# A change to a kernel

A Trainium2 kernel in raw Bass. Each change is traced through the code before it is run; then its result is given, and at the end why.

## The inputs

From the reference program:

~~~python
D_MODEL = 1024
BATCH = 1
SEQ = 128
DEPTH = 1
DEC_BATCH = 1
DEC_SEQ = 1024
PAST_LEN = 128
GRID_W = 64
CHUNK = 128
A_GROUPS = 4
A_GROUP_DIM = 128
A_WIDTH = A_GROUPS * A_GROUP_DIM
MLA_HEADS = 4
QK_NOPE = 128
QK_ROPE = 64
ROPE_DIM = QK_ROPE
V_DIM = 128
Q_RANK = 384
KV_RANK = 256
B_WIDTH = MLA_HEADS * V_DIM
Q_BLOCK = 128
ROPE_THETA = 10000.0
IN_COLS = 2 * A_WIDTH + Q_RANK + KV_RANK + ROPE_DIM
SPLITS = (A_WIDTH, 2 * A_WIDTH, 2 * A_WIDTH + Q_RANK, 2 * A_WIDTH + Q_RANK + KV_RANK)
MIX_WIDTH = A_WIDTH + B_WIDTH
N_KEYS = 128
N_EXPERTS = N_KEYS * N_KEYS
PEER_HEADS = 8
PEER_HALF = 128
PEER_QDIM = 2 * PEER_HALF
PEER_TOPK = 16
PEER_BLOCK = 128
ALPHA = (2.0 * DEPTH) ** 0.25
BETA = (8.0 * DEPTH) ** -0.25
EPS = 1e-6
kernel_name = "hybrid_diffusion_chunkmlp_mla_peer_step"
_drawn_inputs = setup_inputs
def setup_inputs(seed: int = 0) -> dict:
    key = jax.random.key(seed)
    ks = jax.random.split(key, 32)
    f32 = jnp.float32
    nrm = lambda k, shape, s: jax.random.normal(k, shape, f32) * s
    L, D = DEPTH, D_MODEL
    return {
        "x_prompt": nrm(ks[0], (BATCH, SEQ, D), 1.0),
        "x_sample": nrm(ks[1], (DEC_BATCH, DEC_SEQ, D), 1.0),
        "cache_ckv": nrm(ks[2], (DEC_BATCH, L, PAST_LEN, KV_RANK), 1.0),
        "cache_krope": nrm(ks[3], (DEC_BATCH, L, PAST_LEN, ROPE_DIM), 1.0),
        "c": nrm(ks[4], (DEC_BATCH, D), 1.0),
        "c_ctx": nrm(ks[5], (D,), 1.0),
        "w_mod": nrm(ks[6], (L, D, 6 * D), D ** -0.5),
        "b_mod": nrm(ks[7], (L, 6 * D), 0.01),
        "w_in": nrm(ks[8], (L, D, IN_COLS), D ** -0.5),
        "w_s": nrm(ks[9], (L, A_GROUPS, CHUNK, CHUNK), CHUNK ** -0.5),
        "b_s": 1.0 + nrm(ks[10], (L, A_GROUPS, CHUNK), 0.01),
        "g_q": 1.0 + nrm(ks[11], (L, Q_RANK), 0.01),
        "w_qb": nrm(ks[12], (L, Q_RANK, MLA_HEADS * (QK_NOPE + QK_ROPE)), Q_RANK ** -0.5),
        "g_kv": 1.0 + nrm(ks[13], (L, KV_RANK), 0.01),
        "w_kvb": nrm(ks[14], (L, KV_RANK, MLA_HEADS * (QK_NOPE + V_DIM)), KV_RANK ** -0.5),
        "w_o": nrm(ks[15], (L, MIX_WIDTH, D), BETA * MIX_WIDTH ** -0.5),
        "ln1_g": 1.0 + nrm(ks[16], (L, D), 0.01),
        "ln1_b": nrm(ks[17], (L, D), 0.01),
        "w_pq": nrm(ks[18], (L, D, PEER_HEADS * PEER_QDIM), D ** -0.5),
        "sub_keys": nrm(ks[19], (L, PEER_HEADS, 2, N_KEYS, PEER_HALF), PEER_HALF ** -0.5),
        "u_tab": nrm(ks[20], (L, N_EXPERTS, D), D ** -0.5),
        "v_tab": nrm(ks[21], (L, N_EXPERTS, D), BETA),
        "ln2_g": 1.0 + nrm(ks[22], (L, D), 0.01),
        "ln2_b": nrm(ks[23], (L, D), 0.01),
    }
def setup_inputs(seed=0):
    import zlib
    import numpy as np
    out = dict(_drawn_inputs(seed))
    spreads = {}
    factors = {'cache_ckv': 4.936,
     'cache_krope': 6.761,
     'b_s': 6.266,
     'g_q': 8.0,
     'g_kv': 5.393,
     'ln2_g': 5.634,
     'ln2_b': 5.816}
    for name, (base, spread) in spreads.items():
        noise = np.random.default_rng([zlib.crc32(name.encode()), seed]).standard_normal(out[name].shape)
        drawn = base * np.exp(spread * noise) if base else spread * noise
        out[name] = __import__('jax').numpy.asarray(drawn.astype(out[name].dtype))
    for name, factor in factors.items():
        out[name] = (out[name] * factor).astype(out[name].dtype)
    return out
~~~

## The kernel

This version passes the check below. Parts that the changes do not touch are left out, as marked.

~~~python
import itertools
import math
from contextlib import ExitStack
import numpy as np
import concourse.bass as bass
from concourse import mybir
F32 = mybir.dt.float32
F32R = mybir.dt.float32r
BF16 = mybir.dt.bfloat16
U32 = mybir.dt.uint32
ALU = mybir.AluOpType
ACT = mybir.ActivationFunctionType
AX = mybir.AxisListType
P = 128
D = 1024
DK = D // P
SEQ, DEC, PAST = 128, 1024, 128
T = SEQ + DEC
NT = T // P
G, GD = 4, 128
AW = G * GD
H, NOPE, ROPE, VD = 4, 128, 64, 128
# ... lines 23 to 26 left out
KT = NT + 1
NKS = (KT - 1) * P
CW = 384
SCALE = 1.0 / math.sqrt(NOPE + ROPE)
PH, NKEY, TOPK = 8, 128, 16
HS = 2 * PH
PAIRS = PH * TOPK
NE = NKEY * NKEY
# ... lines 35 to 42 left out
U = 8
SW = D + 2 * P
STILES = (6, 7, 8)
DENSE = ((3, 4, 5), (0, 1, 2))
LAST = NT - 1
NS = len(STILES)
ND = len(DENSE)
GRID = NE * CW
ZW = 1536
# ... lines 52 to 67 left out
        self.eng, self.sem, self.n = eng, sem, 0
# ... lines 69 to 76 left out
        self.eng, self.sem, self.n = eng, sem, 0
# ... lines 78 to 81 left out
def build(nc, a):
    es = ExitStack()
    used = set()
    def sb(stack, name, shape, dt=F32):
        return stack.enter_context(nc.sbuf_tensor(name, shape, dt))
    def sem(name):
        assert name not in used
        used.add(name)
        return es.enter_context(nc.semaphore(name))
# ... lines 91 to 97 stand in the diff
        modc = sb(es, "modc", [P, 6 * DK, 2])
        sp1 = sb(es, "sp1", [P, 2, DK, 2])
        silu = sb(es, "silu", [P, DK, 2])
        slots = sb(es, "slots", [P, NT, SW])
        carry = sb(es, "carry", [P, 2 * D])
        work = sb(es, "work", [P, 2 * DK * 512])
        first_in = [sem(f"f_{n}") for n in ("u0", "u1", "v0", "v1")]
        with ExitStack() as mid:
            big = sb(mid, "big", [P, KT * H * P * 2])
# ... lines 107 to 109 left out
            mixer_inputs(nc, a, sb, sem, PS, ident, modc, sp1, silu, slots, carry, work, big, krT, kT, vv, g_dram)
            placed = [sem(f"g_placed{d}") for d in range(len(DMA_TILES))]
            lists_of = middle(nc, a, sb, sem, PS, ident, modc, sp1, silu, slots, carry, work, first_in, big, krT, kT, vv, x1_dram, gate_dram, g_dram, placed)
        experts(nc, a, sb, sem, PS, slots, carry, work, first_in, lists_of, x1_dram, g_dram, gate_dram, placed)
def cells_of(g_dram, i):
    return g_dram[1][:, :] if i in DENSE[1] else g_dram[0][:, :, :, :].rearrange("c p k (t o) -> (c p k t) o", o=1)
def place(pool, slots, g_dram, placed, d, h, first=0, last=TOPK):
# ... lines 117 to 125 left out
def mixer_inputs(nc, a, sb, sem, PS, ident, modc, sp1, silu, slots, carry, work, big, krT, kT, vv, g_dram):
    with ExitStack() as c:
# ... lines 128 to 157 left out
        sd = sb(c, "sd", [P, G + 2])
        rs = sb(c, "rs", [P, G + 2])
        NJ, NM = 2 * DK, 4
        free = work[:, 4352:7424]
        sel = sb(c, "sel_a", [3, 2])
        flat = slots[:, :, :].rearrange("p n c -> p (n c)")
        wm = [tile[:, k * DK * 512:(k + 1) * DK * 512] for tile in (big, flat) for k in range(2)]
# ... lines 165 to 176 stand in the diff
        xl, x1l, rl = sem("a_x"), sem("a_xone"), sem("a_rot")
        h_ready, z_ready = sem("a_h"), sem("a_z")
        gelu_u, gelu_v, sq_q, sq_kv, sd_ready = (sem(f"a_{n}") for n in ("gu", "gv", "sqq", "sqkv", "sd"))
        chain, var_ready, v_std, lat_ready, gate_ready, mixed = (sem(f"a_{n}") for n in (
            "chain", "var", "vstd", "lat", "gate", "mixed"))
# ... lines 182 to 186 left out
        with nc.Block() as block:
            @block.sync
            def _(sp):
                sp.dma_start(cond[:, :, :], a["cond"]).then_inc(cl, 16)
                sp.dma_start(mrow[2:3, :, :], a["b_mod"]).then_inc(cl, 16)
                for ch in range(NM):
                    sp.dma_start(wm[ch], a["w_mod"][ch, :, :]).then_inc(ml[ch], 16)
                sp.dma_start(xt[:, :, :], a["xT"][0, :, :, :]).then_inc(xl, 16)
# ... lines 195 to 200 stand in the diff
                for dst, src in ((b_s, "b_s"), (g_q, "g_q"), (g_kv, "g_kv")):
                    sp.dma_start(dst[:, :], a[src]).then_inc(wl, 16)
                for dst, src in ((w_s, "w_s"), (w_qn, "w_qn"), (w_qr, "w_qr")):
                    sp.dma_start(dst[:, :, :], a[src]).then_inc(wl, 16)
# ... lines 205 to 214 left out
            def _(pool):
                pool.memset(ident[:, :], 0.0).then_inc(id0, 1)
                pool.wait_ge(id0, 1)
                pool.affine_select(out=ident[:, :], in_=ident[:, :], compare_op=ALU.not_equal, fill=1.0,
                                   base=0, pattern=[[-1, P]], channel_multiplier=1).then_inc(id1, 1)
                pool.wait_ge(id1, 1)
                pool.wait_ge(mod_ready, 1)
                pool.memset(krT[ROPE:P, 0, :], 0.0).then_inc(zero_set, 1)
                pool.wait_ge(zero_set, 1)
                pool.memset(krT[0:ROPE, 1, :], 0.0).then_inc(zero_set, 1)
# ... lines 225 to 227 left out
                for b in range(NZ):
                    if b >= 4:
                        pool.wait_ge(zeroed[b % 4], b // 4 * 16)
                    at = b * P * ZW
                    pool.dma_start(g_dram[1][at:at + P * ZW, :].rearrange("(p c) o -> p (c o)", p=P),
                                   zero).then_inc(zeroed[b % 4], 16)
                for b in range(P // TB):
                    for part in range(4):
                        pool.wait_ge(zeroed[part], (NZ // 4 + b) * 16)
                        ks = slice(part * NKEY // 4, (part + 1) * NKEY // 4)
                        pool.dma_start(g_dram[0][ZB + b, :, ks, :].rearrange("p k t -> p (k t)"),
                                       zero[:, 0:NKEY // 4 * TB]).then_inc(zeroed[part], 16)
                for k in range(4):
                    pool.wait_ge(zeroed[k], (NZ // 4 + P // TB) * 16)
            def rotate(dve, out, ps, heads):
                for half in range(2):
                    for part in range(heads):
                        o = out[:, part * ROPE:(part + 1) * ROPE].rearrange("p (a b f) -> p a b f", a=2, b=2)
# ... lines 246 to 249 left out
            def dve_tile(dve, i, m):
                ch = Count(dve, chain)
# ... lines 252 to 339 left out
            def act_tile(act, i, slot, first=False, last=False, end=False):
# ... lines 341 to 350 left out
                key = 0 if first else i * P + P
# ... lines 352 to 361 left out
                act.activation(vv[:, row, :], PS[6][:, :], ACT.Copy).then_inc(v_ev, 1)
                act.wait_ge(tra, i + 1)
                act.activation(flat[:, bass.ds(i * SW, 4 * P)].rearrange("p (g t) -> p g t", g=G), PS[5][:, :].rearrange("p (g t) -> p g t", g=G),
                               ACT.Copy).then_inc(ao_ev, 1)
                act.wait_ge(trq, i + 1)
                act.activation(flat[:, bass.ds(i * SW + D, 2 * P)].rearrange("p (h t) -> p h t", h=2), PS[7][:, 0:2 * P].rearrange("p (h t) -> p h t", h=2),
                               ACT.Copy).then_inc(qr_ev, 1)
            @block.scalar
            def _(act):
# ... lines 371 to 375 left out
                mod_h(act, 1, 1, 1, src=hT1)
                act.wait_ge(k_mm, 1)
                act.activation(kT[:, :, P:2 * P], PS[7][:, :].rearrange("p (h t) -> p h t", h=H),
# ... lines 379 to 384 stand in the diff
                act.dma_start(a["new_ckv"], ckv[:, :]).then_inc(stored, 16)
# ... lines 386 to 459 left out
            def _(pe):
# ... lines 461 to 463 left out
                def columns(ch):
                    pe.wait_ge(m_row, ch + 1)
                    for k in range(4):
                        at = 8 * ch + 2 * k
# ... lines 468 to 470 left out
                for ch in range(NM):
                    pe.wait_ge(ml[ch], 16)
# ... lines 473 to 475 left out
                    mm.then_inc(m_used, 1)
                    if ch:
                        columns(ch - 1)
                columns(NM - 1)
                pe.wait_ge(kl, 48)
# ... lines 481 to 486 stand in the diff
                finish(pe, 0)
# ... lines 488 to 495 left out
def middle(nc, a, sb, sem, PS, ident, modc, sp1, silu, slots, carry, work, first_in, big, krT, kT, vv, x1_dram, gate_dram, g_dram, placed):
    NH = NT * H
    NSLOT = NH + 8
    CAND = PAIRS + 8
# ... lines 500 to 506 stand in the diff
        if n <= H:
            if n < H:
                number("mod", 2 * n)
            if n:
                number("use", 2 * n - 1)
                if not 2 <= 2 * n - 1 < 6:
                    number("use2", 2 * n - 1)
            if n < H:
                number("mod", 2 * n + 1)
# ... lines 516 to 547 stand in the diff
        return n + b if n < H else H + 3 * (n - H) + b
    def width(n, b):
# ... lines 550 to 556 stand in the diff
        bo = sb(c, "bo", [P, H, P])
# ... lines 558 to 570 left out
        mv = sb(c, "mv1", [P, 2])
# ... lines 572 to 578 stand in the diff
        itb = sb(c, "itb", [P, HS, TOPK], BF16)
# ... lines 580 to 584 left out
        key = sb(c, "key", [P, HS, TOPK, TOPK], BF16)
        eq = sb(c, "eq", [P, HS, TOPK, TOPK], BF16)
# ... lines 587 to 599 left out
        flat = big[:, :]
# ... lines 601 to 609 left out
        NU, BU, UD = P // U, TB // U, 3
# ... lines 611 to 619 left out
        wr_in = [sem(f"b_wr{k}") for k in range(2)]
        free = [sem(f"b_free{k}") for k in range(2)]
        w_mm, const_in, x1_out, gate_out = (sem(f"b_{n}") for n in ("wmm", "const", "x1out", "gateout"))
        row_in, x_in = ([sem(f"b_{n}{k}") for k in range(2)] for n in ("rowin", "xin"))
        s_ready, m_part, m_max, b_ready, e_ev, r_sum, r_ready, t_ready, t_ev, av_ready, n_ready, bo_ev = (
            sem(f"b_{n}") for n in ("s", "mp", "mm", "b", "e", "rsum", "r", "t", "tev", "av", "n", "bo"))
        k_ready, sel_ready, sp_ready = (sem(f"b_{n}") for n in ("k16", "sel", "sp"))
        xa, ve_ready, sd_ready, x1_ready, chain = (sem(f"b_{n}") for n in ("xa", "ve", "sd", "x1", "chain"))
# ... lines 628 to 630 left out
        def emptied(*key):
            w = W[key]
            return free[w % 2], w // 2 + 1
        with nc.Block() as block:
            @block.sync
            def _(sp):
                def load(*key):
# ... lines 638 to 645 stand in the diff
                        sp.wait_ge(w_mm, W["turn", i - 2, 1] + 1)
                    sp.dma_start(xt[:, i % 2, :], a["x"][i * P:(i + 1) * P, :]).then_inc(x_in[i % 2], 16)
                for n in range(NSLOT):
                    i, h = divmod(n, H)
                    if n < H:
                        for k in range(2):
                            load("mod", 2 * n + k)
                            if 2 * n + k >= 2:
                                sp.wait_ge(w_mm, W[("use2" if ("use2", 2 * n + k - 2) in W else "use"), 2 * n + k - 2] + 1)
                            sp.dma_start(mrow[2:3, k, :], a["b_row"][2 * n + k:2 * n + k + 1, :]).then_inc(row_in[k], 16)
# ... lines 656 to 674 stand in the diff
                            load_x(i + 1)
                    if n == H:
                        for ch in (6, 7):
                            sp.wait_ge(*emptied("use", ch))
# ... lines 679 to 685 stand in the diff
                    sp.dma_start(work[:, (2 + k) * D:(3 + k) * D], a["v"][k, :, :]).then_inc(first_in[2 + k], 16)
                for b in range(len(ONE_HOT) * P // TB):
                    sp.wait_ge(st_ev, 2 * BU * (b + 1))
                    sp.dma_start(g_dram[0][AT + b, :, :, :], stage[:, b % 2, :, :]).then_inc(st_out[b % 2], 16)
# ... lines 690 to 709 left out
            def _(pe):
                def bank(*key):
                    w = W[key]
                    if w >= 2:
                        pe.wait_ge(free[w % 2], w // 2)
                    return PS[6 + w % 2]
                def weights(*key):
                    at = WEIGHTS.index(key)
                    pe.wait_ge(wr_in[at % 2], (at // 2 + 1) * 16)
                    return wr[:, at % 2, :]
                def mod(ch):
# ... lines 721 to 743 left out
                def mix(i, half):
                    if half == 0:
                        pe.wait_ge(bo_ev, H * (i + 1))
                    w, ps = weights("mix", i, half), bank("mix", i, half)
                    for k in range(DK):
                        left = slots[:, i, k * P:(k + 1) * P] if k < G else bo[:, k - G, :]
                        mm = pe.matmul(ps[:, :], left, w[:, k * 512:(k + 1) * 512], start=(k == 0), stop=(k == DK - 1))
                    mm.then_inc(w_mm, 1)
                def turn(i, half):
                    ps = bank("turn", i, half)
                    pe.wait_ge(x1_ready, i + 1)
                    for k in range(4):
                        at = (4 * half + k) * P
                        mm = pe.transpose(ps[:, k * P:(k + 1) * P], xt[:, i % 2, at:at + P], ident[:, :])
                    mm.then_inc(w_mm, 1)
                def back(i, half):
                    ps = bank("back", i, half)
                    for k in range(4):
# ... lines 762 to 786 stand in the diff
                    key0 = P if i else 0
                    for b in range(groups(n)):
# ... lines 789 to 792 left out
                        pe.matmul(PS[b][:, 0:w], slots[:, i, (G + h) * P:(G + h + 1) * P], kT[:, h, ks],
                                  start=True, stop=False)
                        at = DK * P + (h // 2) * P
                        pe.matmul(PS[b][:, 0:w], slots[:, i, at:at + P], krT[:, h % 2, ks],
                                  start=False, stop=True).then_inc(s_ready, 1)
                def turned(n, first, last):
                    for b in range(first, min(last, groups(n) if n < NH else 1)):
# ... lines 800 to 802 left out
                        if n and b == 0:
                            pe.wait_ge(n_ready, n)
# ... lines 805 to 823 left out
                def turn_ids(d):
                    for w in range(2):
                        at = DK * P + w * P
# ... lines 827 to 841 left out
                for n in range(NSLOT):
# ... lines 843 to 851 left out
                    if n <= H:
                        if n < H:
                            mod(2 * n)
# ... lines 855 to 858 left out
                        if n < H:
                            mod(2 * n + 1)
# ... lines 861 to 892 stand in the diff
                            turn_ids(d)
# ... lines 894 to 898 left out
            def _(act):
                def bank(*key):
                    w = W[key]
                    act.wait_ge(w_mm, w + 1)
                    return PS[6 + w % 2], free[w % 2]
                def row(ch):
                    ps, f = bank("mod", ch)
                    if ch >= 2:
                        last = W["use2", ch - 2] if ("use2", ch - 2) in W else W["use", ch - 2]
                        act.wait_ge(w_mm, last + 1)
                    act.activation(mrow[0:2, ch % 2, :], ps[0:2, :], ACT.Copy).then_inc(f, 1)
                def use(ch):
                    ps, f = bank("use", ch)
                    if 2 <= ch < 6:
                        act.activation(modc[:, 3 * DK + 4 * (ch - 2):3 * DK + 4 * (ch - 1), :],
                                       ps[:, 0:8].rearrange("p (k m) -> p k m", k=4), ACT.Copy).then_inc(f, 1)
# ... lines 915 to 917 left out
                    act.activation(to[0][:, sl], ps[:, :], ACT.Copy).then_inc(f, 1)
                    ps, f = bank("use2", ch)
                    act.activation(to[1][:, sl], ps[:, :], ACT.Copy).then_inc(f, 1)
                def modulate(i, half):
                    m = 1 if i else 0
                    ps, f = bank("turn", i, half)
                    if i == 0:
                        act.wait_ge(sp_ready, 1)
                    for k in range(4):
                        kk = 4 * half + k
                        ins = act.activation(slots[:, i, kk * P:(kk + 1) * P], ps[:, k * P:(k + 1) * P], ACT.Identity,
                                             bias=modc[:, 3 * DK + kk, m:m + 1], scale=sp1[:, 1, kk, m:m + 1])
                    ins.then_inc(f, 1)
# ... lines 931 to 944 stand in the diff
                        act.wait_ge(listed, 4 * (i - 1) + g + 1)
                    act.activation(s[:, 4 * g:4 * g + 4, :], ps[:, :].rearrange("p (l k) -> p l k", l=4),
                                   ACT.Copy).then_inc(f, 1)
                def spread(i, g):
                    n = 4 * i + g
                    act.wait_ge(key_in, n + 1)
                    if n == 0:
                        act.wait_ge(gate_out, 32)
                    if i:
                        act.wait_ge(decoded, i)
                    sl = slice(4 * g, 4 * g + 4)
                    act.activation(key[:, sl, :, :], itb[:, sl, :].rearrange("p l (k o) -> p l k o", o=1).to_broadcast(
                        [P, 4, TOPK, TOPK]), ACT.Copy).then_inc(key_out, 1)
                def exps(i):
                    act.wait_ge(e_in, i + 1)
                    act.activation(ex[:, :, :], fs[:, :, :], ACT.Exp).then_inc(e_out, 1)
# ... lines 961 to 992 left out
                def staged(n):
# ... lines 994 to 996 left out
                    for e in range(2):
                        f = 2 * n + e
                        act.wait_ge(sc_mm, f + 1)
                        at = (n % BU) * U + e * (U // 2)
                        act.activation(stage[:, b % 2, :, at:at + U // 2],
                                       PS[f % 4][:, :].rearrange("p (t i) -> p i t", t=U // 2),
                                       ACT.Copy).then_inc(st_ev, 1)
                def weighted(n):
# ... lines 1005 to 1008 left out
                    for k in range(UD, U):
                        ins = act.activation(cb[:, n % 2, k, :], e2[:, n % 2, k, :], ACT.Copy,
# ... lines 1011 to 1015 left out
                for n in range(NSLOT):
# ... lines 1017 to 1034 stand in the diff
                        norm(n)
                    if n <= H:
                        if n < H:
                            row(2 * n)
                        if n:
                            use(2 * n - 1)
# ... lines 1041 to 1063 stand in the diff
                    for x in slot_units[n]:
                        weighted(x)
# ... lines 1066 to 1069 left out
            def _(dve):
                ch = Chain(dve, chain)
# ... lines 1072 to 1086 left out
                def total(n):
# ... lines 1088 to 1090 left out
                    if n >= 2:
                        dve.wait_ge(n_ready, n - 1)
                    dve.reciprocal(ri[:, n % 2:n % 2 + 1], sm[:, :]).then_inc(r_ready, 1)
                    dve.wait_ge(r_ready, n + 1)
# ... lines 1095 to 1101 stand in the diff
                            dve.wait_ge(*emptied("use2", ch_))
                        dve.tensor_scalar(sp1[:, 1, :, :], modc[:, 4 * DK:5 * DK, :], 1.0, None,
                                          ALU.add).then_inc(sp_ready, 1)
                    for half in range(2):
                        w = W["mix", i, half]
                        dve.wait_ge(w_mm, w + 1)
                        sl = slice(half * 512, (half + 1) * 512)
                        dve.tensor_tensor(r[:, sl], gate[:, sl], PS[6 + w % 2][:, :], ALU.mult).then_inc(free[w % 2], 1)
                    for half in range(2):
                        w = W["mix", i, half]
                        dve.wait_ge(*emptied("mix", i, half))
# ... lines 1113 to 1127 left out
                def lists(i, g):
                    sl4 = range(4 * g, 4 * g + 4)
                    dve.wait_ge(*emptied("score", i, g))
                    if i and g == 0:
                        dve.wait_ge(key_out, 4 * i)
                    for half in range(2):
                        sl = slice(half * 8, half * 8 + 8)
                        for l in sl4:
                            ins = dve.max(top[:, l, sl], s[:, l, :])
                        ch.step(ins)
                        for l in sl4:
                            ins = dve.max_index(ti[:, l, sl], top[:, l, sl], s[:, l, :])
                        if half == 0:
                            ch.step(ins)
                            for l in sl4:
                                ins = dve.match_replace(s[:, l, :], top[:, l, sl], s[:, l, :], LOW)
                            ch.step(ins)
                    ins.then_inc(listed, 1)
                    dve.wait_ge(listed, 4 * i + g + 1)
                    dve.tensor_copy(itb[:, 4 * g:4 * g + 4, :], ti[:, 4 * g:4 * g + 4, :]).then_inc(key_in, 1)
                    pair = top[:, 4 * g:4 * g + 4, :].rearrange("p (h w) k -> p h w k", w=2)
                    dve.tensor_tensor(
                        cand[:, :, 0:PAIRS].rearrange("p h (a b) -> p h a b", b=TOPK),
                        pair[:, :, 0, 0:8].rearrange("p h (a o) -> p h a o", o=1).to_broadcast([P, 2, 8, TOPK]),
                        pair[:, :, 1, :].rearrange("p h (o b) -> p h o b", o=1).to_broadcast([P, 2, 8, TOPK]),
                        ALU.add)
                    ch.step(dve.tensor_tensor(cand[:, :, PAIRS:CAND], pair[:, :, 0, 8:TOPK],
                                              pair[:, :, 1, 0:1].to_broadcast([P, 2, 8]), ALU.add))
                    if i and g == 0:
                        dve.wait_ge(e_out, i)
                    for half in range(2):
                        sl = slice(half * 8, half * 8 + 8)
                        for h in range(2):
                            ins = dve.max(fs[:, 2 * g + h, sl], cand[:, h, :])
                        ch.step(ins)
                        for h in range(2):
                            ins = dve.max_index(fp[:, 2 * g + h, sl], fs[:, 2 * g + h, sl], cand[:, h, :])
                        ch.step(ins)
                        if half == 0:
                            for h in range(2):
                                ins = dve.match_replace(cand[:, h, :], fs[:, 2 * g + h, sl], cand[:, h, :], LOW)
                            ch.step(ins)
                def decode(i):
# ... lines 1171 to 1231 left out
                def one_hot(n):
# ... lines 1233 to 1236 left out
                    at = idxb[:, d, :, x * U:(x + 1) * U]
# ... lines 1238 to 1249 left out
                for n in range(NSLOT):
                    i, h = divmod(n, H)
                    if n < NH:
                        total(n)
                    if n + 1 < NH:
# ... lines 1255 to 1266 stand in the diff
                dve.wait_ge(const, 1)
# ... lines 1268 to 1272 left out
def experts(nc, a, sb, sem, PS, slots, carry, work, first_in, lists_of, x1_dram, g_dram, gate_dram, placed):
# ... lines 1274 to 1282 left out
    PIECES = {1 + 5 * x: divmod(x, 3) for x in range(3 * H + 4)}
# ... lines 1284 to 1290 left out
    with ExitStack() as c:
# ... lines 1292 to 1307 left out
        key = gate_0[:, :].bitcast(BF16).rearrange("p (l k s) -> p l k s", k=TOPK, s=TOPK)
# ... lines 1309 to 1331 left out
        ve = sb(c, "ve2", [P, 1])
        sd = sb(c, "sd2", [P, 1])
# ... lines 1334 to 1342 left out
        ROWS = ((ln_g, a["ln2_g"]), (ln_b, a["ln2_b"]), (gate_0[:, :], gate_dram[0, :, :]),
# ... lines 1344 to 1354 left out
        h_r, h_l, u_r, u_l, v_r, v_l = (sem(f"f_{n}") for n in ("hr", "hl", "ur", "ul", "vr", "vl"))
        a_mm, a_ev, c_f, c_r, c_l, v_mm, acc_read = (sem(f"f_{n}") for n in (
# ... lines 1357 to 1364 stand in the diff
            def _(sp):
                def load_x1(n):
                    if n:
                        sp.wait_ge(x1_used, n)
                    sp.dma_start(x1_of(n), x1_dram[NORM[n] * P:(NORM[n] + 1) * P, :]).then_inc(x1_in, 16)
                def store_y(n):
                    sp.wait_ge(y_ready, n + 1)
# ... lines 1372 to 1381 left out
                for g in range(GT):
# ... lines 1383 to 1406 left out
                    if NEt - 30 <= g < NEt - 10 and g % 5 == 0:
                        if g == NEt - 13:
                            sp.wait_ge(placed[3], PAIRS * 16)
                        dst, src = ROWS[(g - NEt + 30) // 5]
# ... lines 1411 to 1500 left out
            def gelu_pair(act, b):
                act.wait_ge(u_dot, 2 * b + 2)
                at = slice(2 * b % 8, 2 * b % 8 + 2)
# ... lines 1504 to 1508 left out
            def _(act):
# ... lines 1510 to 1518 left out
                def spread(half):
                    act.wait_ge(key_in, H * LAST + 2 * half + 2)
                    if half:
                        act.wait_ge(decoded, LAST + 1)
                    act.activation(key[:, :, :, :],
                                   itb[:, 8 * half:8 * half + 8, :].rearrange("p l (k o) -> p l k o", o=1).to_broadcast(
                                       [P, 8, TOPK, TOPK]), ACT.Copy).then_inc(key_out, 1)
                def exps():
                    act.wait_ge(e_in, LAST + 1)
                    act.activation(fs[:, :, :], fs[:, :, :], ACT.Exp).then_inc(e_out, 1)
                split_h(0)
                for g in range(-3, GT):
# ... lines 1531 to 1558 left out
                    if g - 1 in PIECES:
                        part, piece = PIECES[g - 1]
# ... lines 1561 to 1574 left out
            def _(dve):
# ... lines 1576 to 1740 left out
                for g in range(-3, GT):
# ... lines 1742 to 1763 left out
                    if g in PIECES:
                        part, piece = PIECES[g]
# ... lines 1766 to 1805 left out
def kernel(x_prompt, x_sample, cache_ckv, cache_krope, c, c_ctx, w_mod, b_mod, w_in, w_s, b_s,
# ... lines 1807 to 1826 left out
    arrays = {
# ... lines 1828 to 1839 left out
        "w_qn": rows(wqb[:, :, :NOPE].reshape(QR, -1), QK),
        "w_qr": rows(wqb[:, :, NOPE:].reshape(QR, -1), QK),
        "w_kn": rows(wkvb[:, :, :NOPE].reshape(KVR, -1), KK),
        "w_v": rows(wkvb[:, :, NOPE:].reshape(KVR, -1), KK),
        "cckT": rows(n["cache_ckv"][0, 0].T, KK),
        "ckrT": n["cache_krope"][0, 0].T,
        "rot": table,
# ... lines 1847 to 1853 stand in the diff
        "v": n["v_tab"][0].reshape(NE // P, P, D),
# ... lines 1855 to 1870 left out
~~~

## The check

Each version is built for the chip and then run in the instruction-level simulator with its race detector on. The run must end, and the outputs must be finite and agree with the reference within bounds. A version can fail by a data race, a semaphore race, a deadlock, NaN or inf, wrong values, a read of memory that it has not written, or a refusal by the build. The simulator fills memory that was never written with NaN and refuses most reads of bytes that still belong to an earlier tile.

## Change 1, to the kernel above

~~~diff
--- before.py
+++ after.py
@@ -91,7 +91,8 @@
     with es:
         x1_dram = nc.dram_tensor("x1_scratch", [T, D], F32, kind="Internal").ap()
         g_dram = [nc.dram_tensor("g_blocks", [CB, P, NKEY, TB], F32, kind="Internal").ap(),
-                  nc.dram_tensor("g_cells", [GRID, 1], F32, kind="Internal").ap()]
+                  nc.dram_tensor("g_cells", [GRID, 1], F32, kind="Internal").ap(),
+                  nc.dram_tensor("keys_scratch", [4, P, DK * 512], F32, kind="Internal").ap()]
         gate_dram = nc.dram_tensor("gate_scratch", [2, P, D], F32, kind="Internal").ap()
         PS = [es.enter_context(nc.psum_tensor(f"bank{b}", [P, 512], F32)) for b in range(8)]
         ident = sb(es, "ident", [P, P])
@@ -165,12 +166,19 @@
         hT1 = free[:, 0:D].rearrange("p (k t) -> p k t", k=DK)
         mrow = free[0:3, D:3 * D].rearrange("p (c d) -> p c d", c=NM)
         hs = [hT[:, :, :], hT1]
+        NPIECE = 8
+        piece = [flat[:, 8192:10240], big[:, 6144:8192]]
+        piece = [x.rearrange("p (l d) -> p l d", l=4) for x in piece]
+        folded = [flat[:, b * 2048:(b + 1) * 2048] for b in range(2)]
+        sub = big[:, 8192:10240].rearrange("p (l k) -> p l k", l=HS)
+        fold_out, fold_first = [None, sem("a_fold")], (16, 0)
         zero = free[:, D:D + ZW]
         junk = free[:, D + ZW:D + ZW + QR]
         zeroed = [sem(f"a_zero{k}") for k in range(4)]
         zero_set = sem("a_zset")
         cl, wl = sem("a_small"), sem("a_weights")
         ml = [sem(f"a_m{k}") for k in range(NM)]
+        fold_out[0] = ml[3]
         kl, zl = sem("a_kv"), [sem(f"a_in{n}") for n in range(len(Z))]
         silu_ready, m_used, m_row, m_cols, m_made, mod_ready, sel_ready, id0, id1 = (sem(f"a_{n}") for n in (
             "silu", "mused", "mrow", "mcols", "mmade", "mod", "sel", "id0", "id1"))
@@ -195,6 +203,11 @@
                 sp.dma_start(hT1, a["xT"][1, :, :, :]).then_inc(x1l, 16)
                 for dst, src in ((w_kn, "w_kn"), (cckT, "cckT"), (w_v, "w_v")):
                     sp.dma_start(dst[:, :, :], a[src]).then_inc(kl, 16)
+                sp.wait_ge(m_used, 2)
+                for p in range(2):
+                    sp.dma_start(piece[p], a["w_pqT"][p, :, :].rearrange("p (l d) -> p l d", l=4)).then_inc(ml[p], 16)
+                sp.wait_ge(m_used, 3)
+                sp.dma_start(sub[:, :, :], a["sub"]).then_inc(ml[2], 16)
                 for n, (at, w) in enumerate(Z):
                     sp.dma_start(w_in[:, :, at:at + w], a["w_in"][:, :, at:at + w]).then_inc(zl[n], 16)
                 sp.dma_start(rot[:, :, :], a["rot"][0, :, :, :]).then_inc(rl, 16)
@@ -379,6 +392,23 @@
                                ACT.Copy).then_inc(k_ev, 1)
                 act.wait_ge(v_mm, 1)
                 act.activation(vv[:, 1, :], PS[6][:, :], ACT.Copy).then_inc(v_ev, 1)
+                for b in range(4 * NPIECE):
+                    p, k = divmod(b, 4)
+                    act.wait_ge(m_used, NM + b + 1)
+                    if k == 0 and p >= 2:
+                        act.wait_ge(fold_out[p % 2], fold_first[p % 2] + p // 2 * 16)
+                    act.activation(folded[p % 2][:, k * 512:(k + 1) * 512], PS[b % 4][:, :],
+                                   ACT.Copy).then_inc(m_row, 1)
+                    if k == 3:
+                        act.wait_ge(m_row, NM + b + 1)
+                        g, half = divmod(p, 2)
+                        act.dma_start(g_dram[2][g, :, half * 2048:(half + 1) * 2048], folded[p % 2]).then_inc(
+                            fold_out[p % 2], 16)
+                        if p + 2 < NPIECE:
+                            act.dma_start(piece[p % 2], a["w_pqT"][p + 2, :, :].rearrange(
+                                "p (l d) -> p l d", l=4)).then_inc(ml[p % 2], 16)
+                for k in range(2):
+                    act.wait_ge(fold_out[k], fold_first[k] + NPIECE // 2 * 16)
                 act_gelu(act, 0)
                 act_tile(act, 0, 0, first=True)
                 act.wait_ge(lat_ready, 1)
@@ -481,6 +511,17 @@
                 pe.wait_ge(mod_ready, 1)
                 keys(pe, cckT)
                 values(pe, cckT)
+                pe.wait_ge(ml[2], 32)
+                for p in range(NPIECE):
+                    pe.wait_ge(ml[p % 2], (p // 2 + 2) * 16)
+                    for k in range(4):
+                        b = 4 * p + k
+                        pe.wait_ge(m_row, max(NM, NM + b - 3))
+                        for l in range(4):
+                            mm = pe.matmul(PS[b % 4][:, l * NKEY:(l + 1) * NKEY], piece[p % 2][:, l, k * P:(k + 1) * P],
+                                           sub[:, 4 * (p // 2) + l, :], start=True, stop=True)
+                        mm.then_inc(m_used, 1)
+                pe.wait_ge(m_row, NM + 4 * NPIECE)
                 project(pe, 0, 0, first=True)
                 project(pe, 1, 1)
                 pe.wait_ge(wl, nw * 16)
@@ -500,7 +541,7 @@
     W, WEIGHTS = {}, []
     def number(*key):
         W[key] = len(W)
-        if key[0] in ("mod", "mix", "query"):
+        if key[0] in ("mod", "mix", "score"):
             WEIGHTS.append(key)
     for n in range(NSLOT):
         i, h = divmod(n, H)
@@ -516,32 +557,24 @@
                 number("use", 2 * n)
                 if not 2 <= 2 * n < 6:
                     number("use2", 2 * n)
-        if h == 0:
-            if 0 <= i - 2 < NT:
-                number("score", i - 2, 1)
-            if 0 <= i - 1 < NT:
-                number("mix", i - 1, 0)
-                number("mix", i - 1, 1)
+        if h == 0 and 0 <= i - 1 < NT:
+            number("mix", i - 1, 0)
+            number("mix", i - 1, 1)
         if h == 1 and 0 <= i - 2 < NT:
-            number("query", i - 2, 2)
+            number("score", i - 2, 2)
         if h == 2:
-            if 0 <= i - 2 < NT:
-                number("score", i - 2, 2)
             if 0 <= i - 1 < NT:
                 number("turn", i - 1, 0)
                 number("turn", i - 1, 1)
             if 0 <= i - 2 < NT:
-                number("query", i - 2, 3)
+                number("score", i - 2, 3)
         if h == 3:
-            if 0 <= i - 2 < NT:
-                number("score", i - 2, 3)
             if i - 2 in STILES:
                 number("back", i - 2, 0)
                 number("back", i - 2, 1)
             if 0 <= i - 1 < NT:
-                number("query", i - 1, 0)
-                number("query", i - 1, 1)
                 number("score", i - 1, 0)
+                number("score", i - 1, 1)
     def groups(n):
         return 1 if n < H else 3
     def grp(n, b):
@@ -550,7 +583,6 @@
         return P if n < H else CW
     with ExitStack() as c:
         wr = work[:, :].rearrange("p (b c) -> p b c", b=2)
-        sub = sb(c, "sub", [P, HS, NKEY])
         pr = sb(c, "pr", [P, NKS])
         prT = sb(c, "prT", [P, NKS])
         on = sb(c, "on", [P, VD])
@@ -572,7 +604,6 @@
         ve = sb(c, "ve1", [P, 1])
         sd = sb(c, "sd1", [P, 1])
         rs = sb(c, "rs1", [P, 1])
-        qs = sb(c, "qs", [P, 2, 4, P])
         s = carry[:, :].rearrange("p (l k) -> p l k", l=HS)
         top = sb(c, "top", [P, HS, TOPK])
         ti = sb(c, "ti", [P, HS, TOPK], U32)
@@ -638,8 +669,8 @@
                     at = WEIGHTS.index(key)
                     if at >= 2:
                         sp.wait_ge(w_mm, W[WEIGHTS[at - 2]] + 1)
-                    name = {"mod": "w_mod2", "mix": "w_o", "query": "w_pq"}[key[0]]
-                    sp.dma_start(wr[:, at % 2, :], a[name][key[-1], :, :]).then_inc(wr_in[at % 2], 16)
+                    src = {"mod": a["w_mod2"], "mix": a["w_o"], "score": g_dram[2]}[key[0]]
+                    sp.dma_start(wr[:, at % 2, :], src[key[-1], :, :]).then_inc(wr_in[at % 2], 16)
                 def load_x(i):
                     if i >= 2:
                         sp.wait_ge(x1_out, (i - 1) * 16)
@@ -656,19 +687,18 @@
                     if n == 0:
                         for dst, src in ((ln_g, "ln1_g"), (ln_b, "ln1_b")):
                             sp.dma_start(dst[:, :], a[src]).then_inc(const_in, 16)
-                        sp.dma_start(sub[:, :, :], a["sub"]).then_inc(const_in, 16)
                         load_x(0)
                         load_x(1)
                     if h == 0 and 0 <= i - 1 < NT:
                         load("mix", i - 1, 0)
                         load("mix", i - 1, 1)
                     if h == 1 and 0 <= i - 2 < NT:
-                        load("query", i - 2, 2)
+                        load("score", i - 2, 2)
                     if h == 2 and 0 <= i - 2 < NT:
-                        load("query", i - 2, 3)
+                        load("score", i - 2, 3)
                     if h == 3 and 0 <= i - 1 < NT:
-                        load("query", i - 1, 0)
-                        load("query", i - 1, 1)
+                        load("score", i - 1, 0)
+                        load("score", i - 1, 1)
                         sp.wait_ge(x1_ready, i)
                         sp.dma_start(x1_dram[(i - 1) * P:i * P, :], xt[:, (i - 1) % 2, :]).then_inc(x1_out, 16)
                         if i + 1 < NT:
@@ -679,7 +709,7 @@
                             sp.wait_ge(*emptied("use2", ch))
                         for m in range(2):
                             sp.dma_start(gate_dram[m, :, :], gl[:, m, :]).then_inc(gate_out, 16)
-                sp.wait_ge(w_mm, W["query", LAST, 3] + 1)
+                sp.wait_ge(w_mm, W["score", LAST, 3] + 1)
                 for k in range(2):
                     sp.dma_start(work[:, k * D:(k + 1) * D].rearrange("p (k c) -> p k c", k=DK),
                                  a["u"][k, :, :, :]).then_inc(first_in[k], 16)
@@ -762,25 +792,14 @@
                         at = (4 * half + k) * P
                         mm = pe.transpose(ps[:, k * P:(k + 1) * P], slots[:, i, at:at + P], ident[:, :])
                     mm.then_inc(w_mm, 1)
-                def query(i, g):
+                def score(i, g):
                     if g == 0:
                         pe.wait_ge(*emptied("turn", i, 0))
                         pe.wait_ge(*emptied("turn", i, 1))
-                    w, ps = weights("query", i, g), bank("query", i, g)
-                    for l in range(4):
-                        for k in range(DK):
-                            at = (l * DK + k) * P
-                            mm = pe.matmul(ps[:, l * P:(l + 1) * P], w[:, at:at + P], slots[:, i, k * P:(k + 1) * P],
-                                           start=(k == 0), stop=(k == DK - 1))
-                    mm.then_inc(w_mm, 1)
-                def score(i, g):
-                    ps = bank("score", i, g)
-                    pe.wait_ge(*emptied("query", i, g))
-                    if i == 0 and g == 0:
-                        pe.wait_ge(const_in, 48)
-                    for l in range(4):
-                        mm = pe.matmul(ps[:, l * NKEY:(l + 1) * NKEY], qs[:, g % 2, l, :], sub[:, 4 * g + l, :],
-                                       start=True, stop=True)
+                    w, ps = weights("score", i, g), bank("score", i, g)
+                    for k in range(DK):
+                        mm = pe.matmul(ps[:, :], slots[:, i, k * P:(k + 1) * P], w[:, k * 512:(k + 1) * 512],
+                                       start=(k == 0), stop=(k == DK - 1))
                     mm.then_inc(w_mm, 1)
                 def dots(n):
                     i, h = divmod(n, H)
@@ -861,32 +880,24 @@
                             use(2 * n)
                             if not 2 <= 2 * n < 6:
                                 second(2 * n)
-                    if h == 0:
-                        if 0 <= i - 2 < NT:
-                            score(i - 2, 1)
-                        if 0 <= i - 1 < NT:
-                            mix(i - 1, 0)
-                            mix(i - 1, 1)
+                    if h == 0 and 0 <= i - 1 < NT:
+                        mix(i - 1, 0)
+                        mix(i - 1, 1)
                     if h == 1 and 0 <= i - 2 < NT:
-                        query(i - 2, 2)
+                        score(i - 2, 2)
                     if h == 2:
-                        if 0 <= i - 2 < NT:
-                            score(i - 2, 2)
                         if 0 <= i - 1 < NT:
                             turn(i - 1, 0)
                             turn(i - 1, 1)
                         if 0 <= i - 2 < NT:
-                            query(i - 2, 3)
+                            score(i - 2, 3)
                     if h == 3:
-                        if 0 <= i - 2 < NT:
-                            score(i - 2, 3)
                         if i - 2 in STILES:
                             back(i - 2, 0)
                             back(i - 2, 1)
                         if 0 <= i - 1 < NT:
-                            query(i - 1, 0)
-                            query(i - 1, 1)
                             score(i - 1, 0)
+                            score(i - 1, 1)
                     if n == NH + 2:
                         pe.wait_ge(routed, max(ONE_HOT) + 1)
                         for d in range(len(ONE_HOT)):
@@ -931,14 +942,6 @@
                 def back(i, half):
                     ps, f = bank("back", i, half)
                     act.activation(slots[:, i, half * 512:(half + 1) * 512], ps[:, :], ACT.Copy).then_inc(f, 1)
-                def query(i, g):
-                    ps, f = bank("query", i, g)
-                    n = 4 * i + g
-                    if n >= 2:
-                        p = ("score", (n - 2) // 4, (n - 2) % 4)
-                        act.wait_ge(w_mm, W[p] + 1)
-                    act.activation(qs[:, g % 2, :, :], ps[:, :].rearrange("p (l t) -> p l t", l=4),
-                                   ACT.Copy).then_inc(f, 1)
                 def score(i, g):
                     ps, f = bank("score", i, g)
                     if i:
@@ -1017,18 +1020,15 @@
                     i, h = divmod(n, H)
                     if n <= NH:
                         turned(n)
-                    if 0 <= n - 2 * H - 1 < LAST * H:
-                        spread(*divmod(n - 2 * H - 1, H))
-                    if h == 0 and i >= 3:
-                        exps(i - 3)
+                    if 0 <= n - 2 * H < LAST * H:
+                        spread(*divmod(n - 2 * H, H))
+                    if h == 3 and 0 <= i - 2 < LAST:
+                        exps(i - 2)
                     if h == 1 and 0 <= i - 1 < NT:
                         root(i - 1)
-                    if h == 2:
-                        if 0 <= i - 2 < NT:
-                            score(i - 2, 2)
-                        if 0 <= i - 1 < NT:
-                            modulate(i - 1, 0)
-                            modulate(i - 1, 1)
+                    if h == 2 and 0 <= i - 1 < NT:
+                        modulate(i - 1, 0)
+                        modulate(i - 1, 1)
                     if n + 1 < NH:
                         exp(n + 1)
                     if n < NH:
@@ -1041,23 +1041,17 @@
                         if n < H:
                             row(2 * n + 1)
                             use(2 * n)
-                    if h == 0 and 0 <= i - 2 < NT:
-                        score(i - 2, 1)
                     if h == 1 and 0 <= i - 2 < NT:
-                        query(i - 2, 2)
+                        score(i - 2, 2)
                     if h == 2 and 0 <= i - 2 < NT:
-                        query(i - 2, 3)
+                        score(i - 2, 3)
                     if h == 3:
-                        if 0 <= i - 2 < NT:
-                            score(i - 2, 3)
                         if i - 2 in STILES:
                             back(i - 2, 0)
                             back(i - 2, 1)
                         if 0 <= i - 1 < NT:
-                            query(i - 1, 0)
-                        if 0 <= i - 1 < NT:
-                            query(i - 1, 1)
                             score(i - 1, 0)
+                            score(i - 1, 1)
                     if n == NH + 2:
                         for d in range(len(ONE_HOT)):
                             ids_row(d)
@@ -1095,7 +1089,7 @@
                 def residual_in(i):
                     gate = gate_s[:, :] if i else gate_p
                     if i == 0:
-                        dve.wait_ge(const_in, 48)
+                        dve.wait_ge(const_in, 32)
                         for ch_ in range(6):
                             dve.wait_ge(*emptied("use", ch_))
                         for ch_ in range(2):
@@ -1255,12 +1249,12 @@
                         highest(n + 1)
                     if h == 1 and 0 <= i - 1 < NT:
                         residual_out(i - 1)
-                    if h == 0 and i >= 3:
-                        decode(i - 3)
+                    if h == 3 and 0 <= i - 2 < LAST:
+                        decode(i - 2)
                     if h == 0 and i - 1 == LAST:
                         residual_in(LAST)
-                    if 0 <= i - 2 < LAST:
-                        lists(i - 2, h)
+                    if 0 <= n + 1 - 2 * H < LAST * H:
+                        lists(*divmod(n + 1 - 2 * H, H))
                     if h == 0 and 0 <= i - 1 < LAST:
                         residual_in(i - 1)
                 dve.wait_ge(av_ready, NH)
@@ -1357,8 +1351,8 @@
             "amm", "aev", "cf", "cr", "cl", "vmm", "accr"))
         u_dot, s_gelu, c_mul, v_done = (sem(f"f_{n}") for n in ("udot", "sgelu", "cmul", "vdone"))
         sum_mm, sc_ready, half_ready = (sem(f"f_{k}") for k in ("summm", "scale", "half"))
-        chain, r_ready, x1_used, ve_ready, sd_ready, n_ready, y_mul, y_ready = (sem(f"f_{n}") for n in (
-            "chain", "r", "x1u", "ve", "sd", "n", "ym", "y"))
+        chain, x1_used, ve_ready, sd_ready, n_ready, y_mul, y_ready = (sem(f"f_{n}") for n in (
+            "chain", "x1u", "ve", "sd", "n", "ym", "y"))
         A, ACC = PS[0:2], PS[2:8]
         with nc.Block() as block:
             @block.sync
@@ -1847,7 +1841,7 @@
         "w_o": n["w_o"][0].reshape(DK, P, 2, 512).transpose(2, 1, 0, 3).reshape(2, P, DK * 512),
         "ln1_g": every_row(n["ln1_g"][0]),
         "ln1_b": every_row(n["ln1_b"][0]),
-        "w_pq": n["w_pq"][0].reshape(DK, P, 4, 4, P).transpose(2, 1, 3, 0, 4).reshape(4, P, 4 * DK * P),
+        "w_pqT": n["w_pq"][0].reshape(2, 512, 4, 4, P).transpose(2, 0, 4, 3, 1).reshape(8, P, 4 * 512),
         "sub": n["sub_keys"][0].reshape(HS, NKEY, P).transpose(2, 0, 1),
         "uv": np.concatenate([n["u_tab"][0], n["v_tab"][0]], axis=1),
         "u": n["u_tab"][0].reshape(NE // P, P, DK, P).transpose(0, 3, 2, 1),
~~~

### Trace

1. The hunks, in order.
- build: new DRAM scratch g_dram[2], [4, 128, 4096].
- mixer_inputs names: views piece, folded and sub on flat/big, one semaphore a_fold, and ml[3] doubling as fold_out[0].
- mixer sync: waits on m_used, two piece loads on ml[0] and ml[1], sub on ml[2].
- mixer scalar: 32 evacuations PS[0..3] to folded, 8 stores, 6 reloads.
- mixer PE: 32 groups of 4 matmuls.
- middle numbering: query vanishes, score carries weights; sub and qs buffers dropped.
- middle sync: score loads from g_dram[2], const_in has 2 loads, final wait renamed.
- middle PE: score is an 8-step accumulation over D.
- middle scalar and vector: query removed, spread/exps/decode/lists moved, const_in 48 to 32.
- experts: r_ready removed. kernel: w_pq becomes w_pqT.

2. Is the algebra the same? w_pq is reshaped (2,512,4,4,128) = (half, d, g, l, j) and transposed to (g, half, j, l, d), so index p = 2g+half, partition j, columns l*512+d. The matmul takes piece[:, l, k*P:(k+1)*P] as [j, d] and sub[:, 4*(p//2)+l, :] as [j, key], giving [d, key] at columns l*128. folded column k*512 of half 0 or 1 lands at g_dram[2][g, :, half*2048 + k*512], so D chunk 4*half+k. The new score reads w[:, k*512:(k+1)*512] for k = 0..7 against slots chunk k. The result is [token, (l key)], which s expects. The values match the two-stage product up to fp32 rounding.

3. Bounds and overlaps. flat has 9*1280 = 11520 columns, big 10*4*128*2 = 10240. wm occupies big[0:8192] and flat[0:8192]. piece[0] = flat[8192:10240] avoids wm; piece[1] = big[6144:8192] lies in wm[1]; folded lies in wm[2]; sub = big[8192:10240] avoids wm. piece[1] is loaded after m_used 2, when chunk 1's matmuls are complete. folded is first written after m_used 5, past chunk 2. Any further aliases made in lines 128 to 157 are not printed and are not guessed at.

4. Can ml mix increments? ml[0] is at 16 from w_mod. The piece load follows m_used 2, hence PE's wait at 16, and brings it to 32. PE waits (p//2+2)*16: p=0 wants 32, p=2 wants 48, p=6 wants 80. Reloads for p+2 are issued by ACT after m_used NM+4p+4, so PE has passed the earlier value and finished reading the piece. ml[2] goes 16 then 32 after m_used 3, matching the wait at 32. ml[3] goes from 16 through four stores to 80, and the final wait is 16+4*16 = 80; fold_out[1] ends at 64. Only one completion is in flight on each.

5. PSUM. For b=0..3 PE waits m_row 4; for b=4 it wants 5, meaning group 0 is copied; for b=31, 32, meaning group 27. ACT waits m_used 4+b+1. Four start=True matmuls per bank use disjoint columns and nothing accumulates, which the Trainium skill's PSUM page permits. project waits m_row 36, so all four banks are clear. keys and values use PS[7] and PS[6], outside this set.

6. folded reuse and store. At k=3 ACT waits m_row NM+b+1, its own last copy, before issuing the DMA. At p=2 it waits fold_out[0] at 32, one store done. At p=3 fold_out[1] must be 16. Before act_tile(0), which writes slots over flat[0:], ACT waits for all eight stores. The DRAM scratch is therefore complete before ACT leaves the block, and middle's reads come in a later Block. The Trainium skill's DMA page asks for exactly the full completion count, and these waits supply it.

7. Could the sync waits deadlock? m_used 3 needs w_mod chunks, cond and b_mod, all issued earlier. keys needs kl 48, issued before the waits. The printed waits give no need for w_in or rot before m_used 3. ACT does keys, values, then fold, the same order as PE.

8. Bank numbering in middle. Per tile step: mix0, mix1, score2, turn0, turn1, score3, back pair, score0, score1. PE and sync follow this order. ACT does modulate before score3 in h=2, and back before score0 in h=3. DVE frees the mix banks in residual_in. score2's bank needs mix0's release, given at h=0; turn1's needs score2's, given by ACT at h=1. WEIGHTS and load order are equal, and each load waits for the matmuls two weights back. score(LAST,3) is at n=42 < 44, and is the last weight, so the tail wait before overwriting work holds.

9. Removed waits. emptied("query") guarded qs, and const_in 48 guarded sub; both buffers are gone. The turn waits moved into score at g == 0, and groups 1 to 3 follow on the same PE queue. back still comes after score(i,3) on PE, so ACT's overwrite of slots is behind it. const_in has two loads, 32, and DVE waits 32.

10. Moved list work. lists(i,g) runs at n = 4i+g+7: lists(0,0) at 7 where score(0,0) is, lists(0,1) at 8, lists(0,2) at 9 with score(0,2), lists(0,3) at 10 with score(0,3). spread(i,g) runs at 4i+g+8, one slot later. decode(i) and exps(i) run at 4i+11.
Is slot 11 circular? ACT does spread(0,3), whose key_in came from slot 10, then exps(0), which waits for decode(0). DVE does total and highest, then decode(0), then lists(1,0), which waits key_out 4, e_out 1 and score(1,0). ACT reaches score(1,0) after exps. That goes forward.

11. Overwrites. itb, fs and fp of tile i are replaced only after key_out 4i and e_out i; spread(1,0) at slot 12 waits decoded 1, from slot 11. s group g is rewritten after listed 4(i-1)+g+1, done four slots before. Last: lists(7,3) at 38, spread(7,3) and decode(7) at 39, all under 44. Counts equal the old ones (32 lists, 8 decodes). The first spread at slot 8 still waits gate_out 32, issued by sync at n=4.

12. The body of decode and the schedule in slot_units are left out. r_ready in experts has no printed use; the removal balances the added a_fold. middle loses 8 KiB and 4 KiB of SBUF, and the mixer adds no buffer, only views.

13. Weighing: no printed fault is found. The riskiest new access is the fold through flat/big and g_dram[2]; the final `act.wait_ge(fold_out[k], ...)` closes it before slots are written and before middle loads the keys. What remains open is unseen aliases of flat[8192:] and big[8192:]. The forecast is that the version will pass.

Verdict before the run: it passes the check (chance of passing: 80 in 100).

### Result

The version passed the check. It also gave the right result on a Trainium2 chip.

## Why change 1 passed

A near version failed with a semaphore race:

~~~text
SemaphoreRace: PE (I-766) waits for semaphore $114 a_m2 >= 16, which can be met by SP (I-56) (incremented it to 16) and also by SP (I-63) (incremented it to 32): on hardware the wait may pass after either.
~~~

From that version to this one (the hunks that bear on the fault; 3 others are left out):

~~~diff
--- before.py
+++ after.py
@@ -204,4 +204,8 @@
                 for dst, src in ((w_kn, "w_kn"), (cckT, "cckT"), (w_v, "w_v")):
                     sp.dma_start(dst[:, :, :], a[src]).then_inc(kl, 16)
+                sp.wait_ge(m_used, 2)
+                for p in range(2):
+                    sp.dma_start(piece[p], a["w_pqT"][p, :, :].rearrange("p (l d) -> p l d", l=4)).then_inc(ml[p], 16)
+                sp.wait_ge(m_used, 3)
                 sp.dma_start(sub[:, :, :], a["sub"]).then_inc(ml[2], 16)
                 for n, (at, w) in enumerate(Z):
~~~

The delicate point is reusing `ml[2]`. SP raises it to 16 with the third `w_mod` load and to 32 with `sub`. PE waits for 16 before chunk 2's matmuls, and later `pe.wait_ge(ml[2], 32)` guards `sub`. `sp.wait_ge(m_used, 3)` stands in front of the `sub` load. `m_used` reaches 3 only from chunk 2's matmuls, which follow PE's wait at 16, so the second increment cannot exist while that wait is open.

The near version issued `sub` on `ml[2]` with no such wait. Its message names this: the wait on a_m2 >= 16 can be met by SP (I-56), to 16, or SP (I-63), to 32. The rule comes from the message. The Trainium skill's DMA page gives the hardware ground: two DMAs in flight on one semaphore can fill its count from each other's engine completions.

`ml[0]` and `ml[1]` are raised again only after `sp.wait_ge(m_used, 2)`, when PE has passed both of its waits at 16. Later reloads follow ACT's `act.wait_ge(m_used, NM + b + 1)`, so PE has passed the earlier piece wait and finished reading that piece. Where the near version issued its piece loads is not printed, and its message names only the SP pair on `ml[2]`.

The trace in hindsight. Step 4 decided it, with "`ml[2]` goes 16 then 32 after m_used 3"; step 13 instead ranked the fold through flat, big and g_dram[2] as riskiest, and did not name this wait.

Step 11 has a false count: "done four slots before". `score(i, 1)` runs at slot 4i+7 and `lists(i-1, 1)` at 4i+4, three slots; groups 0, 2 and 3 are four. The listed wait still holds.

Step 10 took it that decode satisfies `act.wait_ge(e_in, i + 1)`; its body is left out. Step 3 left open unseen aliases of flat[8192:] and big[8192:]. The pass settles, for the simulator, that neither causes a failure; the chip run gave the right result.

To carry over. When a change reuses a DMA semaphore for a second load, check that the second load is issued only after an event that proves the wait on the first value has been passed, or that the increments which that wait counts have been made.
